# A change to a kernel

A Trainium2 kernel in raw Bass. Each change is traced through the code before it is run; then its result is given, and at the end why.

## The inputs

From the reference program:

~~~python
D_MODEL = 2048
BATCH = 1
SEQ = 512
DEPTH = 1
DEC_BATCH = 8
DEC_SEQ = 8
PAST_LEN = 4096
PAGE_SIZE = 128
D_SSM = D_MODEL // 2
SSM_GROUP_CH = 16
SSM_GROUPS = D_SSM // SSM_GROUP_CH
SSM_STATE = 64
DT_MIN = 1e-3
DT_MAX = 1e-1
D_CONV = D_MODEL // 2
CONV_WIDTH = 3
N_IN = 2 * D_SSM + 4 * D_CONV + 2 * D_MODEL
SPLIT_POINTS = (D_SSM, 2 * D_SSM, 2 * D_SSM + D_CONV, 2 * D_SSM + 2 * D_CONV,
                2 * D_SSM + 3 * D_CONV, 2 * D_SSM + 4 * D_CONV,
                2 * D_SSM + 4 * D_CONV + D_MODEL)
DN_ALPHA = (2 * DEPTH) ** 0.25
DN_BETA = (8 * DEPTH) ** -0.25
LN_EPS = 1e-5
kernel_name = 's5_shortconv_gated_hybrid_step'
_drawn_inputs = setup_inputs
def setup_inputs(seed: int = 0) -> dict:
    key = jax.random.key(seed)
    ks = jax.random.split(key, 24)
    f32 = jnp.float32
    nrm = lambda k, shape, s: jax.random.normal(k, shape, f32) * s
    G, P, GC = SSM_GROUPS, SSM_STATE, SSM_GROUP_CH
    x_prompt = nrm(ks[0], (BATCH, SEQ, D_MODEL), 1.0)
    x_sample = nrm(ks[1], (DEC_BATCH, DEC_SEQ, D_MODEL), 1.0)
    state_ssm_re = nrm(ks[2], (DEPTH, DEC_BATCH, G, P), 0.3)
    state_ssm_im = nrm(ks[3], (DEPTH, DEC_BATCH, G, P), 0.3)
    state_conv = nrm(ks[4], (DEPTH, DEC_BATCH, CONV_WIDTH - 1, D_CONV), 1.0)
    w_in = nrm(ks[5], (DEPTH, D_MODEL, N_IN), D_MODEL ** -0.5)
    ssm_a_re = -0.5 + nrm(ks[6], (DEPTH, G, P), 0.01)
    n_idx = jnp.arange(P, dtype=f32) * math.pi
    ssm_a_im = n_idx + nrm(ks[7], (DEPTH, G, P), 0.01)
    ssm_log_dt = jax.random.uniform(ks[8], (DEPTH, G), f32,
                                    math.log(DT_MIN), math.log(DT_MAX))
    ssm_b_re = nrm(ks[9], (DEPTH, G, P, GC), (2 * GC) ** -0.5)
    ssm_b_im = nrm(ks[10], (DEPTH, G, P, GC), (2 * GC) ** -0.5)
    ssm_c_re = nrm(ks[11], (DEPTH, G, GC, P), P ** -0.5)
    ssm_c_im = nrm(ks[12], (DEPTH, G, GC, P), P ** -0.5)
    ssm_d = nrm(ks[13], (DEPTH, D_SSM), 1.0)
    w_glu = nrm(ks[14], (DEPTH, D_SSM, D_SSM), D_SSM ** -0.5)
    w_out_a = nrm(ks[15], (DEPTH, D_SSM, D_MODEL), DN_BETA * D_SSM ** -0.5)
    conv_w = nrm(ks[16], (DEPTH, CONV_WIDTH, D_CONV), CONV_WIDTH ** -0.5)
    w_out_c = nrm(ks[17], (DEPTH, D_CONV, D_MODEL), DN_BETA * D_CONV ** -0.5)
    w_o = nrm(ks[18], (DEPTH, D_MODEL, D_MODEL), DN_BETA * D_MODEL ** -0.5)
    ln_g = 1.0 + nrm(ks[19], (DEPTH, D_MODEL), 0.01)
    ln_b = nrm(ks[20], (DEPTH, D_MODEL), 0.01)
    return {'x_prompt': x_prompt, 'x_sample': x_sample,
            'state_ssm_re': state_ssm_re, 'state_ssm_im': state_ssm_im,
            'state_conv': state_conv, 'w_in': w_in,
            'ssm_a_re': ssm_a_re, 'ssm_a_im': ssm_a_im, 'ssm_log_dt': ssm_log_dt,
            'ssm_b_re': ssm_b_re, 'ssm_b_im': ssm_b_im,
            'ssm_c_re': ssm_c_re, 'ssm_c_im': ssm_c_im, 'ssm_d': ssm_d,
            'w_glu': w_glu, 'w_out_a': w_out_a, 'conv_w': conv_w,
            'w_out_c': w_out_c, 'w_o': w_o, 'ln_g': ln_g, 'ln_b': ln_b}
def setup_inputs(seed=0):
    import zlib
    import numpy as np
    out = dict(_drawn_inputs(seed))
    spreads = {}
    factors = {'ssm_a_re': 4.312,
     'ssm_c_re': 5.743,
     'ssm_c_im': 5.844,
     'w_glu': 4.853,
     'ln_g': 5.808,
     'ln_b': 5.738}
    for name, (base, spread) in spreads.items():
        noise = np.random.default_rng([zlib.crc32(name.encode()), seed]).standard_normal(out[name].shape)
        drawn = base * np.exp(spread * noise) if base else spread * noise
        out[name] = __import__('jax').numpy.asarray(drawn.astype(out[name].dtype))
    for name, factor in factors.items():
        out[name] = (out[name] * factor).astype(out[name].dtype)
    return out
~~~

## The kernel

This version passes the check below. Parts that the changes do not touch are left out, as marked.

~~~python
import numpy as np
import concourse.bass as bass
import concourse.mybir as mybir
from concourse.alu_op_type import AluOpType as ALU
F32 = mybir.dt.float32
F32R = mybir.dt.float32r
I32 = mybir.dt.int32
ACT = mybir.ActivationFunctionType
P = 128
D_MODEL = 2048
D_SSM = 1024
D_CONV = 1024
SEQ = 512
DEC_B = 8
DEC_T = 8
TOK = SEQ + DEC_B * DEC_T
TH = TOK // 2
KH = 8
KX = D_MODEL // P
NB = D_SSM // P
PAIRS = 32
STATE = 64
GC = 16
FINE = 16
COARSE = SEQ // FINE
SCAN_ENDS = 1 + DEC_B
ALPHA = float(2.0 ** 0.25)
LN_EPS = 1e-5
GELU_C = 0.044715
GELU_S = 2.0 * float(np.sqrt(2.0 / np.pi))
ROT_P = 2 * FINE + 2 * COARSE
C0 = 4 * 2 * 32
H0 = 4 * 2 * DEC_B
HOST_W = C0 + H0 + 1
CONV_W = 3 + 2 * DEC_B
QPAD = SEQ + 2 + DEC_B * (DEC_T + 2)
SETUP = PAIRS + NB * STATE
H_U = 0
H_CONV = H_U + 2 * NB
H_OUTC = H_CONV + 8 * NB
H_GLU = H_OUTC + 3 * KX
H_OUTA = H_GLU + 3 * NB
H_O = H_OUTA + 3 * KX
HALVES = H_O + 2 * KX
S_CONV = NB
S_OUTC = S_CONV + 4 * NB
S_GLU = S_OUTC + 2 * KX
S_OUTA = S_GLU + 2 * NB
S_O = S_OUTA + 2 * KX
POOL_BLOCKS = list(range(2, KX - 1, 3))
DVE_BLOCKS = [n for n in range(KX) if n not in POOL_BLOCKS]
MAGIC = 12582912.0
LOG2E = 1.4426950408889634
LN2_HI = 0.693359375
LN2_LO = -2.12194440e-4
TWO_PI = 2.0 * np.pi
PI_A = 6.28125
PI_B = float(np.float32(np.round((TWO_PI - PI_A) * 2.0 ** 20) / 2.0 ** 20))
PI_C = float(TWO_PI - PI_A - PI_B)
PI_LESS = 3.1415925
U_STORES = 16 * 5
B_STORES = 16 * 4 * NB
CONV_BU, CONV_C = (2, 5, 8, 11), (9, 15)
OUTC_BU, OUTC_C = (2, 4, 6, 8), (8, 11)
CONV_KEEP = (5, 8, 11, 14)
OUTC_KEEP = (5, 7, 9, 11)
class Steps:
    def __init__(self, sem, start=0):
        self.sem, self.base, self.k = sem, start, 0
    def at(self, base):
        self.base, self.k = base, 0
    def mark(self, ins):
        ins.then_inc(self.sem, 1)
        self.k += 1
    def value(self):
        return self.base + self.k
def build(nc, d):
    sb = lambda name, shape, dt=F32: nc.alloc_sbuf_tensor(name, shape, dt)
    sem = nc.alloc_semaphore
# ... lines 80 to 85 left out
    mask2 = sb("mask2", [P, 2])
    scan_mask = sb("scan_mask", [P, TOK])
    ones = sb("ones", [P, P])
# ... lines 89 to 94 left out
        def __init__(self, at):
            self.at = at
# ... lines 97 to 111 left out
    bb = r("bb", [P, NB, 2, STATE])
    bb_hi = r("bb_hi", [P, NB, 2, 2, STATE], F32R)
    bb_lo = r("bb_lo", [P, NB, 2, 2, STATE], F32R)
# ... lines 115 to 117 left out
    rot_all = r("rot_all", [P, PAIRS * ROT_P])
    mag_all = r("mag_all", [P, PAIRS])
    after_setup = r.at
    par3 = r("par3", [P, 3, SETUP])
    b_par = r("b_par", [P, 2, NB * STATE])
    s_dt, s_mag, s_x, s_k, s_f, s_p, s_c, s_s = (r(f"set{i}", [P, SETUP]) for i in range(8))
    s_i = r("s_i", [P, SETUP], I32)
    setup_end = r.at
    r = Region(after_setup)
    table1 = r("table1", [P, 2, TOK])
    bu = [r(f"bu{i}", [P, 2, TOK]) for i in range(2)]
# ... lines 129 to 147 left out
    host_blk = r("host_blk", [P, HOST_W])
# ... lines 149 to 171 left out
    acc = nc.alloc_psum_tensor("acc", [P, 2, 2, 512], F32)
    bu_ps = nc.alloc_psum_tensor("bu_ps", [P, 2, 512], F32)
    y_ps = nc.alloc_psum_tensor("y_ps", [P, 2, 512], F32)
    def halves_of(ps):
        return ps[:, :, 0:TH]
    def two(ap):
        return ap.rearrange("p (t n) -> p t n", t=2)
    u_dram = nc.dram_tensor("u_dram", [NB, P, TOK], F32, kind="Internal").ap()
    u_parts = nc.dram_tensor("u_parts", [NB, 4, 4, 32, TOK], F32, kind="Internal").ap()
    b_parts = nc.dram_tensor("b_parts", [NB, 4, 4, 32, 2 * P], F32, kind="Internal").ap()
    y_dram = nc.dram_tensor("y_dram", [NB, P, TOK], F32, kind="Internal").ap()
    part_dram = nc.dram_tensor("part_dram", [KX, P, TOK], F32, kind="Internal").ap()
    raw_loaded = [sem(f"raw_loaded{i}") for i in range(4)]
    hi_ready = sem("hi_ready")
    lo_ready = sem("lo_ready")
    half_done = sem("half_done")
# ... lines 188 to 191 left out
    par_loaded = sem("par_loaded")
    const_loaded = sem("const_loaded")
    dve_step = sem("dve_step")
    sin_in = sem("sin_in")
    sin_out = sem("sin_out")
    rot_ready = sem("rot_ready")
    u_evac = sem("u_evac")
    u_hi_ready = sem("u_hi_ready")
    u_lo_ready = sem("u_lo_ready")
    bb_ready = sem("bb_ready")
    bb_hi_ready = sem("bb_hi_ready")
    bb_lo_ready = sem("bb_lo_ready")
    b_stored = sem("b_stored")
# ... lines 205 to 262 left out
    ones_ready = sem("ones_ready")
    conv_last = sem("conv_last")
    def load_half(sp, h, slot, first=False):
        src = d["w"][h]
        if not first:
            v = sp.snap(h - 3) if not isinstance(h, int) else h - 3
            sp.wait_ge(lo_ready, v)
        sp.dma_start(w_raw[:, slot, :], src).then_inc(raw_loaded[slot], 16)
    block = nc.Block()
    blk = block.__enter__()
    @blk.sync
    def _(sp):
        for k in range(4):
            sp.dma_start(x_raw[:, k, :], d["xT"][k]).then_inc(x_loaded[k], 16)
            if k == 0:
                load_half(sp, 0, 0, True)
        for k in range(1, 4):
            sp.dma_start(x_raw[:, 4 * k:4 * k + 4, :],
                         d["xT"][4 * k:4 * k + 4].rearrange("k p n -> p k n")).then_inc(x_loaded[3 + k], 16)
            load_half(sp, k, k, True)
        sp.dma_start(par3[:, :, :], d["par3"]).then_inc(par_loaded, 16)
        sp.dma_start(b_par[:, :, :], d["b_par"]).then_inc(par_loaded, 16)
        sp.dma_start(conv_par[:, :, :], d["conv_par"]).then_inc(const_loaded, 16)
        sp.dma_start(mask2[:, :], d["mask2"]).then_inc(const_loaded, 16)
        sp.dma_start(scan_mask[:, :], d["scan_mask"]).then_inc(const_loaded, 16)
        sp.dma_start(ln_par[:, :, :], d["ln_par"]).then_inc(const_loaded, 16)
        def phase_u(i, last):
            for l in range(4):
                load_half(sp, i * 4 + (H_U + l + 4), l)
                if l >= 2:
                    s = l - 2
                    dst = u_dram[i * 2 + s]
                    v = sp.snap(i * 2 + (s + 1)) if not last else i * 2 + s + 1
                    sp.wait_ge(u_evac, v)
                    sp.dma_start(dst, u_stage[s][:, :]).then_inc(u_stored[s], 16)
                    parts = [u_parts[i * 2 + s, :, part] for part in range(4)]
                    sp.wait_ge(u_hi_ready, v)
                    sp.dma_start(parts[0], u_hi[s][:, :].bitcast(F32)).then_inc(u_stored[s], 16)
                    sp.dma_start(parts[2], u_hi[s][:, :].bitcast(F32)).then_inc(u_stored[s], 16)
                    sp.wait_ge(u_lo_ready, v)
                    sp.dma_start(parts[1], u_lo[s][:, :].bitcast(F32)).then_inc(u_stored[s], 16)
                    sp.dma_start(parts[3], u_lo[s][:, :].bitcast(F32)).then_inc(u_stored[s], 16)
        with sp.Fori(0, NB // 2 - 1) as i:
            phase_u(i, False)
        def load_block(b):
            a = (d["host_blk"][b], u_dram[b])
            v = sp.snap(b + 1) if not isinstance(b, int) else b + 1
            sp.wait_ge(y_read, v)
            for dst, src in zip((host_blk[:, :], u_blk[:, :]), a):
                sp.dma_start(dst, src).then_inc(blk_loaded, 16)
        def store_y(b):
            dst = y_dram[b]
            v = sp.snap(b + 1) if not isinstance(b, int) else b + 1
            sp.wait_ge(y_made, v)
            sp.dma_start(dst, y_pre[:, :]).then_inc(y_stored, 16)
        def load_pair(b, j):
            a = (u_parts[b, j].rearrange("q r n -> (q r) n"), b_parts[b, j].rearrange("q r n -> (q r) n"))
            if isinstance(b, int):
                if b * 4 + j >= 2:
                    sp.wait_ge(bu_done, (b * 4 + j) * 2 - 2)
            else:
                sp.wait_ge(bu_done, sp.snap(b * 8 + (2 * j - 2)))
            for dst, src in zip((u_pair[j % 2][:, :], b_pair[j % 2][:, :]), a):
                sp.dma_start(dst.bitcast(F32), src).then_inc(pair_loaded[j % 2], 16)
        sp.wait_ge(u_stored[0], U_STORES)
        load_block(0)
        phase_u(NB // 2 - 1, True)
        sp.wait_ge(const_loaded, 64)
        for part in range(4):
            src, ready = ((bb_hi, bb_hi_ready), (bb_lo, bb_lo_ready))[part // 2]
            sp.wait_ge(ready, 2)
            for b in range(NB):
                sp.dma_start(b_parts[b, :, part], src[:, b].rearrange("p c g n -> p (c g n)").bitcast(F32))\
                  .then_inc(b_stored, 16)
        sp.wait_ge(b_stored, B_STORES)
        load_pair(0, 0)
        load_pair(0, 1)
        for s in range(2):
            sp.wait_ge(u_stored[s], U_STORES * NB // 2)
        with sp.Fori(0, 4) as i:
            for l in range(16):
                load_half(sp, i * 16 + (H_CONV + l + 4), l % 4)
                if l - 1 in CONV_BU:
                    j = CONV_BU.index(l - 1) + 2
                    load_pair(i + j // 4, j % 4)
            load_block(i + 1)
            store_y(i)
        def phase_outc(i, last):
# ... lines 351 to 443 left out
        def x_there(k):
            pe.wait_ge(xl_ready, k + 1)
        def phase_u(i, head):
            for l in range(4):
                if l < 2 and not head:
                    fresh(l, i)
                half(i * 4 + (H_U + l), l, l % 2, xh, xl, (l // 2) * KH, l < 2, l >= 2,
                     per_block=x_there if head and l % 2 == 0 else None)
# ... lines 452 to 536 left out
        def merged_there(k):
            pe.wait_ge(xl_ready, KX + k + 1)
# ... lines 539 to 561 left out
    def _(act):
        act.sem_inc(bu_evac, 1)
        act.sem_inc(h_kept, 2)
        def split(h, slot, n, first=False):
            if first:
                act.wait_ge(raw_loaded[slot], 16)
            else:
                act.wait_ge(raw_loaded[slot], n * 16)
            if not (isinstance(h, int) and h < 2):
                act.wait_ge(half_done, h - 1)
            act.activation(w_hi[slot % 2][:, :], w_raw[:, slot, :], ACT.Copy).then_inc(hi_ready, 1)
        def split_next(i, per, h0, l):
            n = h0 + l + 1
            split(i * per + n, n % 4, i * (per // 4) + (n // 4 + 1))
        def evac_sig(dst, h, par, ready, free=True):
            act.wait_ge(half_done, h + 1)
            ins = act.activation(two(dst), halves_of(acc[:, par]), ACT.Sigmoid)
            ins.then_inc(ready, 1)
        def x_high(k):
            act.wait_ge(x_loaded[k if k < 4 else 3 + k // 4], 16)
            act.activation(xh[:, k, :], x_raw[:, k, :], ACT.Copy).then_inc(xh_ready, 1)
        x_high(0)
        split(0, 0, 1, True)
        for k in range(1, KH):
            x_high(k)
        def phase_u(i, head, sines=False):
            for l in range(4):
                split_next(i, 4, H_U, l)
                if head and l < 2:
                    for k in range(4):
                        x_high(KH + 4 * l + k)
                if sines and l == 1:
                    act.wait_ge(sin_in, 1)
                    act.activation(s_s[:, :], s_x[:, :], ACT.Sin).then_inc(sin_out, 1)
                    act.activation(s_c[:, :], s_x[:, :], ACT.Sin, scale=0.5).then_inc(sin_out, 1)
                if l >= 2:
                    s = l - 2
                    act.wait_ge(half_done, i * 4 + (l + 1))
                    if head:
                        act.wait_ge(xl_ready, KX)
                    else:
                        act.wait_ge(u_stored[s], i * U_STORES)
                    act.activation(two(u_stage[s][:, :]), halves_of(acc[:, s]), ACT.Copy)\
                       .then_inc(u_evac, 1)
                    act.wait_ge(u_evac, i * 2 + (s + 1))
                    act.sem_inc(acc_free[s], 1)
                    act.activation(u_hi[s][:, :], u_stage[s][:, :], ACT.Copy).then_inc(u_hi_ready, 1)
        phase_u(0, True)
        phase_u(1, False, True)
        with act.Fori(2, NB // 2) as i:
            phase_u(i, False)
        act.wait_ge(const_loaded, 64)
        act.wait_ge(bb_ready, 2)
        for g in range(2):
            act.activation(bb_hi[:, :, :, g, :], bb[:, :, :, :], ACT.Copy, scale=mask2[:, g:g + 1])\
               .then_inc(bb_hi_ready, 1)
        def decay(p, j, b):
            act.wait_ge(table_free, p + 1)
            act.activation(rmask[j % 2][:, :], scan_mask[:, :], ACT.Copy,
                           scale=mag_blk[:, j:j + 1]).then_inc(rmask_ready, 1)
        def evac_bu(p, j, c):
            act.wait_ge(bu_done, p * 2 + (c + 1))
            if c == 0:
                act.wait_ge(h_ready, p * 2 + 1)
            act.activation(two(bu[j % 2][:, c, :]), halves_of(bu_ps), ACT.Copy).then_inc(bu_evac, 1)
        def keep_states(p, j):
            act.wait_ge(h_ready, p * 2 + 5)
# ... lines 629 to 631 left out
        def keep_conv(cb):
            act.wait_ge(q_read, cb + 2)
            act.activation(last_conv[:, cb, 0, :], q_pad[:, SEQ:SEQ + 2], ACT.Copy).then_inc(conv_last, 1)
            qs = q_pad[:, SEQ + 2:QPAD].rearrange("p (b t) -> p b t", b=DEC_B)
            act.activation(last_conv[:, cb, 1:, :], qs[:, :, DEC_T:], ACT.Copy).then_inc(conv_last, 1)
# ... lines 637 to 783 left out
    def _(dve):
        own = Steps(dve_step)
        def link(ins):
            own.mark(ins)
            dve.wait_ge(dve_step, own.value())
        def mark(ins):
            own.mark(ins)
        def split(h, slot):
            dve.wait_ge(hi_ready, h + 1)
            dve.tensor_tensor(w_lo[slot % 2][:, :], w_raw[:, slot, :], w_hi[slot % 2][:, :].bitcast(F32),
                              ALU.subtract).then_inc(lo_ready, 1)
        def split_next(i, per, h0, l):
            n = h0 + l + 1
            split(i * per + n, n % 4)
# ... lines 798 to 804 left out
        def x_low(k):
            dve.wait_ge(xh_ready, k + 1)
            dve.tensor_tensor(xl[:, k, :], x_raw[:, k, :], xh[:, k, :].bitcast(F32), ALU.subtract)\
               .then_inc(xl_ready, 1)
        x_low(0)
        split(0, 0)
        for k in range(1, KH):
            x_low(k)
        A_RE, A_IM, LOG_DT = par3[:, 0, :], par3[:, 1, :], par3[:, 2, :]
        def exp_reduce(x):
            link(dve.tensor_scalar(s_k[:, :], x, LOG2E, None, ALU.mult))
            link(dve.tensor_scalar(s_k[:, :], s_k[:, :], MAGIC, None, ALU.add))
            link(dve.tensor_scalar(s_k[:, :], s_k[:, :], MAGIC, None, ALU.subtract))
            link(dve.scalar_tensor_tensor(s_f[:, :], s_k[:, :], -LN2_HI, x, ALU.mult, ALU.add))
            link(dve.scalar_tensor_tensor(s_f[:, :], s_k[:, :], -LN2_LO, s_f[:, :], ALU.mult, ALU.add))
        def exp_series():
            link(dve.tensor_scalar(s_p[:, :], s_f[:, :], 1.0 / 5040, None, ALU.mult))
            for n in (720, 120, 24, 6, 2, 1):
                link(dve.scalar_tensor_tensor(s_p[:, :], s_p[:, :], 1.0 / n, s_f[:, :], ALU.add, ALU.mult))
        def exp_scale(out):
            link(dve.tensor_scalar(s_k[:, :], s_k[:, :], 127.0, None, ALU.add))
            link(dve.tensor_scalar(s_k[:, :], s_k[:, :], 0.0, 255.0, ALU.max, ALU.min))
            link(dve.tensor_copy(s_i[:, :], s_k[:, :]))
            link(dve.tensor_scalar(s_i[:, :], s_i[:, :], 23, None, ALU.logical_shift_left))
            link(dve.scalar_tensor_tensor(out, s_p[:, :], 1.0, s_i[:, :].bitcast(F32), ALU.add, ALU.mult))
        def angles():
            link(dve.tensor_tensor(s_x[:, :], A_IM, s_dt[:, :], ALU.mult))
            link(dve.tensor_scalar(s_k[:, :], s_x[:, :], 1.0 / TWO_PI, None, ALU.mult))
            link(dve.tensor_scalar(s_k[:, :], s_k[:, :], MAGIC, None, ALU.add))
            link(dve.tensor_scalar(s_k[:, :], s_k[:, :], MAGIC, None, ALU.subtract))
            for part in (PI_A, PI_B, PI_C):
                link(dve.scalar_tensor_tensor(s_x[:, :], s_k[:, :], -part, s_x[:, :], ALU.mult, ALU.add))
            dve.tensor_scalar(s_x[:, :], s_x[:, :], -PI_LESS, PI_LESS, ALU.max, ALU.min).then_inc(sin_in, 1)
        def phase_and_lam():
            dve.wait_ge(sin_out, 2)
            link(dve.tensor_tensor(s_c[:, :], s_c[:, :], s_c[:, :], ALU.mult))
            link(dve.tensor_scalar(s_c[:, :], s_c[:, :], -2.0, 1.0, ALU.mult, ALU.add))
            st = slice(0, PAIRS)
            link(dve.tensor_tensor(s_f[:, st], s_c[:, st], s_c[:, st], ALU.mult))
            link(dve.tensor_tensor(s_p[:, st], s_s[:, st], s_s[:, st], ALU.mult))
            link(dve.tensor_tensor(s_f[:, st], s_f[:, st], s_p[:, st], ALU.add))
            link(dve.tensor_scalar(s_f[:, st], s_f[:, st], -0.5, 1.5, ALU.mult, ALU.add))
            link(dve.tensor_tensor(fine(0, 0, 1), s_c[:, st].rearrange("p (b j) -> p b j", j=4).unsqueeze(3),
                                   s_f[:, st].rearrange("p (b j) -> p b j", j=4).unsqueeze(3), ALU.mult))
            link(dve.tensor_tensor(fine(1, 0, 1), s_s[:, st].rearrange("p (b j) -> p b j", j=4).unsqueeze(3),
                                   s_f[:, st].rearrange("p (b j) -> p b j", j=4).unsqueeze(3), ALU.mult))
            link(dve.tensor_copy(mag_all[:, :], s_mag[:, st]))
        rot = rot_all[:, :].rearrange("p (b j w) -> p b j w", j=4, w=ROT_P)
        def fine(c, a, b):
            return rot[:, :, :, c * FINE + a:c * FINE + b]
        def coarse(c, a, b):
            return rot[:, :, :, 2 * FINE + c * COARSE + a:2 * FINE + c * COARSE + b]
        def tmp(t, n):
            return t[:, 0:PAIRS * n].rearrange("p (b j n) -> p b j n", j=4, n=n)
        def turn(out, a, by, n):
            e = lambda x: x.to_broadcast([P, NB, 4, n])
            link(dve.tensor_tensor(tmp(s_f, n), a[0], e(by[0]), ALU.mult))
            link(dve.tensor_tensor(tmp(s_p, n), a[1], e(by[1]), ALU.mult))
            link(dve.tensor_tensor(tmp(s_x, n), a[0], e(by[1]), ALU.mult))
            link(dve.tensor_tensor(tmp(s_k, n), a[1], e(by[0]), ALU.mult))
            link(dve.tensor_tensor(out[0], tmp(s_f, n), tmp(s_p, n), ALU.subtract))
            link(dve.tensor_tensor(out[1], tmp(s_x, n), tmp(s_k, n), ALU.add))
        def fine_table(n):
            turn([fine(c, n, 2 * n) for c in (0, 1)], [fine(c, 0, n) for c in (0, 1)],
                 [fine(c, n - 1, n) for c in (0, 1)], n)
        def coarse_start():
            link(dve.memset(coarse(0, 0, 1), 1.0))
            link(dve.memset(coarse(1, 0, 1), 0.0))
            for c in range(2):
                link(dve.tensor_copy(coarse(c, 1, 2), fine(c, FINE - 1, FINE)))
        def coarse_table(n):
            turn([coarse(c, n, n + 1) for c in (0, 1)], [coarse(c, n - 1, n) for c in (0, 1)],
                 [coarse(c, 1, 2) for c in (0, 1)], 1)
            turn([coarse(c, n + 1, 2 * n) for c in (0, 1)], [coarse(c, 1, n) for c in (0, 1)],
                 [coarse(c, n, n + 1) for c in (0, 1)], n - 1)
        ch = slice(PAIRS, SETUP)
        a_re, a_im = A_RE[:, ch], A_IM[:, ch]
        q_re, q_im, w0, w1 = s_s[:, ch], s_c[:, ch], s_mag[:, ch], s_dt[:, ch]
        def zoh_lam():
            link(dve.tensor_tensor(w1, s_mag[:, ch], s_s[:, ch], ALU.mult))
            link(dve.tensor_tensor(w0, s_mag[:, ch], s_c[:, ch], ALU.mult))
            link(dve.tensor_scalar(w0, w0, 1.0, None, ALU.subtract))
            link(dve.tensor_tensor(s_f[:, ch], a_re, a_re, ALU.mult))
            link(dve.tensor_tensor(s_p[:, ch], a_im, a_im, ALU.mult))
            link(dve.tensor_tensor(s_f[:, ch], s_f[:, ch], s_p[:, ch], ALU.add))
            link(dve.reciprocal(s_f[:, ch], s_f[:, ch]))
        def zoh_q():
            link(dve.tensor_tensor(q_re, w0, a_re, ALU.mult))
            link(dve.tensor_tensor(s_p[:, ch], w1, a_im, ALU.mult))
            link(dve.tensor_tensor(q_re, q_re, s_p[:, ch], ALU.add))
            link(dve.tensor_tensor(q_re, q_re, s_f[:, ch], ALU.mult))
            link(dve.tensor_tensor(q_im, w1, a_re, ALU.mult))
            link(dve.tensor_tensor(s_p[:, ch], w0, a_im, ALU.mult))
            link(dve.tensor_tensor(q_im, q_im, s_p[:, ch], ALU.subtract))
            link(dve.tensor_tensor(q_im, q_im, s_f[:, ch], ALU.mult))
        def zoh_b():
            blocks = lambda x: x.rearrange("p (b s) -> p b s", b=NB)
            for c, (qa, qb, op) in enumerate(((q_re, q_im, ALU.subtract), (q_im, q_re, ALU.add))):
                link(dve.tensor_tensor(w0, qa, b_par[:, 0, :], ALU.mult))
                link(dve.tensor_tensor(w1, qb, b_par[:, 1, :], ALU.mult))
                dve.tensor_tensor(bb[:, :, c, :], blocks(w0), blocks(w1), op).then_inc(bb_ready, 1)
                dve.wait_ge(bb_ready, c + 1)
        for h in range(2 * NB):
            split(h + 1, (h + 1) % 4)
            if h >= 2 and h % 4 >= 2:
                s, n = h % 2, h // 4 * 2 + h % 2
# ... lines 911 to 916 left out
                for k in range(4):
                    x_low(KH + 4 * h + k)
            if h == 2:
                dve.wait_ge(par_loaded, 32)
                exp_reduce(LOG_DT)
            if h == 3:
                exp_series()
                exp_scale(s_dt[:, :])
            if h == 4:
                angles()
                link(dve.tensor_tensor(s_dt[:, :], A_RE, s_dt[:, :], ALU.mult))
            if h == 5:
                exp_reduce(s_dt[:, :])
                exp_series()
            if h == 6:
                exp_scale(s_mag[:, :])
                phase_and_lam()
            if h == 7:
                for n in (1, 2, 4):
                    fine_table(n)
            if h == 8:
                fine_table(8)
                coarse_start()
                for n in (2, 3):
                    turn([coarse(c, n, n + 1) for c in (0, 1)], [coarse(c, n - 1, n) for c in (0, 1)],
                         [coarse(c, 1, 2) for c in (0, 1)], 1)
            if h == 9:
                coarse_table(4)
                coarse_table(8)
            if h == 10:
                coarse_table(16)
                dve.sem_inc(rot_ready, 1)
            if h == 11:
                zoh_lam()
            if h == 12:
                zoh_q()
            if h == 13:
                zoh_b()
                dve.memset(ones[:, :], 1.0).then_inc(ones_ready, 1)
        dve.wait_ge(const_loaded, 64)
        for g in range(2):
            dve.wait_ge(bb_hi_ready, g + 1)
            dve.scalar_tensor_tensor(bb_lo[:, :, :, g, :], bb[:, :, :, :], mask2[:, g:g + 1],
                                     bb_hi[:, :, :, g, :].bitcast(F32), ALU.mult, ALU.subtract)\
               .then_inc(bb_lo_ready, 1)
        q_prompt = q_pad[:, 0:SEQ + 2]
        q_sample = q_pad[:, SEQ + 2:QPAD].rearrange("p (b t) -> p b t", b=DEC_B)
        def spread(t, n):
            return t.unsqueeze(1).to_broadcast([P, 2, n])
# ... lines 966 to 1013 left out
        def free(par):
            dve.sem_inc(acc_free[par], 1)
# ... lines 1016 to 1057 left out
        STEPS_CONV = own.value()
# ... lines 1059 to 1082 left out
        CONV_STEPS = 41
# ... lines 1084 to 1087 left out
        STEPS_OUTC = STEPS_CONV + 4 * CONV_STEPS
        OUTC_STEPS = 14
# ... lines 1090 to 1116 left out
        STEPS_GLU = own.value()
# ... lines 1118 to 1144 left out
        STEPS_OUTA = own.value()
# ... lines 1146 to 1170 left out
        STEPS_O = STEPS_OUTA + KX
# ... lines 1172 to 1230 left out
    def _(pool):
        pool.sem_inc(h_ready, 3)
        pool.sem_inc(h_used, 2)
        def make_table(p, s):
            pool.wait_ge(table_free, p + 1)
            at = p * ROT_P
            f = lambda c: rot_all[:, bass.ds(at + c * FINE, FINE)].unsqueeze(1).to_broadcast([P, COARSE, FINE])
            g = lambda c: rot_all[:, bass.ds(at + (2 * FINE + c * COARSE), COARSE)]\
                .unsqueeze(2).to_broadcast([P, COARSE, FINE])
            grid = lambda x: x.rearrange("p (a b) -> p a b", b=FINE)
            for c, (ga, gb) in enumerate(((0, 1), (1, 0))):
                pool_step.mark(pool.tensor_tensor(grid(table[s][:, c, 0:SEQ]), g(ga), f(0), ALU.mult))
                pool_step.mark(pool.tensor_tensor(grid(t_tmp[:, c, :]), g(gb), f(1), ALU.mult))
                sample = rot_all[:, bass.ds(at + c * FINE, DEC_T)].unsqueeze(1).to_broadcast([P, DEC_B, DEC_T])
                pool_step.mark(pool.tensor_copy(
                    table[s][:, c, SEQ:].rearrange("p (b t) -> p b t", b=DEC_B), sample))
            pool.wait_ge(pool_step.sem, pool_step.value())
            for c, op in enumerate((ALU.subtract, ALU.add)):
                out = table[s][:, c, 0:SEQ]
                pool.tensor_tensor(out, out, t_tmp[:, c, :], op).then_inc(table_ready, 1)
        pool_step = Steps(sem("pool_step"))
        def add_frame(p, j):
            s = j % 2
            pool.wait_ge(prod1_ready, p * 2 + 2)
            pool.tensor_tensor(bu[s][:, 0, :], m1[:, 0, :], m2[:, 1, :], ALU.add).then_inc(v_ready, 1)
            pool.tensor_tensor(bu[s][:, 1, :], m1[:, 1, :], m2[:, 0, :], ALU.subtract).then_inc(v_ready, 1)
        def add_back(p, j):
            s = j % 2
            pool.wait_ge(prod2_ready, p * 2 + 2)
            pool.wait_ge(h_used, p + 1)
            pool.wait_ge(h_kept, p + 1)
            pool.tensor_tensor(hst[s][:, 0, :], bu[s][:, 0, :], m2[:, 1, :], ALU.subtract).then_inc(h_ready, 1)
            pool.tensor_tensor(hst[s][:, 1, :], bu[s][:, 1, :], m2[:, 0, :], ALU.add).then_inc(h_ready, 1)
        def block(p0, k0, last):
            pool_step.at(k0)
            for j in range(4):
                add_frame(p0 + j, j)
                if j < 3:
                    make_table(p0 + (j + 1), (j + 1) % 2)
                add_back(p0 + j, j)
            if not last:
                make_table(p0 + 4, 0)
        pool.wait_ge(rot_ready, 1)
        make_table(0, 0)
        per = 6 * 4
        with pool.Fori(0, NB - 1) as b:
            block(b * 4, b * per + 6, False)
            assert pool_step.k == per
        block((NB - 1) * 4, (NB - 1) * per + 6, True)
        pool.wait_ge(rstd_ready, 1)
        pool_step.at((NB - 1) * per + 6 + 18)
        for n in POOL_BLOCKS:
            pool_step.mark(pool.tensor_tensor(r_all[:, n, :], r_all[:, n, :], rstd[:, :], ALU.mult))
            pool.wait_ge(pool_step.sem, pool_step.value())
            pool.tensor_tensor(r_all[:, n, :], r_all[:, n, :], mean_r[:, :], ALU.subtract).then_inc(norm_pool, 1)
    block.__exit__(None, None, None)
def kernel(x_prompt, x_sample, state_ssm_re, state_ssm_im, state_conv, w_in, ssm_a_re, ssm_a_im,
# ... lines 1288 to 1293 left out
    xT = np.ascontiguousarray(tokens.T).reshape(KX, P, TOK)
# ... lines 1295 to 1302 left out
    def side_by_side(v):
        return [v[n + o][k:k + 1] for n in range(0, len(v), 2) for k in range(2) for o in range(2)]
# ... lines 1305 to 1314 left out
    w = np.concatenate(order, 0)
    def two_layouts(a):
        states = a.reshape(PAIRS, 2 * STATE).T
        channels = np.broadcast_to(a.reshape(NB, 8, 1, STATE), (NB, 8, GC, STATE))
        channels = channels.transpose(1, 2, 0, 3).reshape(P, NB * STATE)
        return np.concatenate([states, channels], 1)
    log_dt = np.broadcast_to(f(ssm_log_dt)[0][:, None], (2 * PAIRS, STATE))
    par3 = np.stack([two_layouts(a) for a in (f(ssm_a_re)[0], f(ssm_a_im)[0], log_dt)], 1)
    def channel_rows(a):
        return a.reshape(NB, 8, STATE, GC).transpose(1, 3, 0, 2).reshape(P, NB * STATE)
    b_par = np.stack([channel_rows(f(ssm_b_re)[0]), channel_rows(f(ssm_b_im)[0])], 1)
    host_blk = np.zeros((NB, P, HOST_W), np.float32)
    cv = host_blk[:, :, 0:C0].reshape(NB, 2, STATE, 4, 2, 2, GC)
    cv = np.zeros((NB, 2, STATE, 4, 2, 2, GC), np.float32)
    for part, src in enumerate((ssm_c_re, ssm_c_im)):
# ... lines 1330 to 1341 left out
    mask2 = (np.arange(P)[:, None] // GC % 2 == np.arange(2)[None]).astype(np.float32)
    starts = np.ones(TOK, np.float32)
    starts[0] = 0
    starts[SEQ::DEC_T] = 0
    scan_mask = np.broadcast_to(starts, (P, TOK))
    arrays = {"w": w, "xT": xT, "par3": par3, "b_par": b_par, "host_blk": host_blk,
              "conv_par": conv_par, "ln_par": ln_par, "mask2": mask2, "scan_mask": scan_mask}
    nc = bacc.Bacc("TRN2", target_bir_lowering=False, num_devices=1, dynamic_dma_scratch_size=1024)
    d, feed = {}, {}
    for name, a in arrays.items():
        a = np.ascontiguousarray(a)
        feed[f"in_{name}"] = a
        d[name] = nc.dram_tensor(f"in_{name}", a.shape, F32, kind="ExternalInput").ap()
    for name, shape in (("outT", [KX, P, TOK]), ("out_state", [P, PAIRS, 2, SCAN_ENDS]),
                        ("out_conv", [P, NB, SCAN_ENDS, 2])):
        d[name] = nc.dram_tensor(name, shape, F32, kind="ExternalOutput").ap()
# ... lines 1358 to 1368 left out
~~~

## The check

Each version is built for the chip and then run in the instruction-level simulator with its race detector on. The run must end, and the outputs must be finite and agree with the reference within bounds. A version can fail by a data race, a semaphore race, a deadlock, NaN or inf, wrong values, a read of memory that it has not written, or a refusal by the build. The simulator fills memory that was never written with NaN and refuses most reads of bytes that still belong to an earlier tile.

## Change 1, to the kernel above

~~~diff
--- before.py
+++ after.py
@@ -118,10 +118,12 @@
     rot_all = r("rot_all", [P, PAIRS * ROT_P])
     mag_all = r("mag_all", [P, PAIRS])
     after_setup = r.at
-    par3 = r("par3", [P, 3, SETUP])
+    a_par = r("a_par", [P, 2, SETUP])
+    log_dt = r("log_dt", [P, PAIRS + NB])
     b_par = r("b_par", [P, 2, NB * STATE])
     s_dt, s_mag, s_x, s_k, s_f, s_p, s_c, s_s = (r(f"set{i}", [P, SETUP]) for i in range(8))
     s_i = r("s_i", [P, SETUP], I32)
+    turn_t = [r(f"turn_t{i}", [P, PAIRS * FINE]) for i in range(2)]
     setup_end = r.at
     r = Region(after_setup)
     table1 = r("table1", [P, 2, TOK])
@@ -181,6 +183,11 @@
     b_parts = nc.dram_tensor("b_parts", [NB, 4, 4, 32, 2 * P], F32, kind="Internal").ap()
     y_dram = nc.dram_tensor("y_dram", [NB, P, TOK], F32, kind="Internal").ap()
     part_dram = nc.dram_tensor("part_dram", [KX, P, TOK], F32, kind="Internal").ap()
+    rot = rot_all[:, :].rearrange("p (b j w) -> p b j w", j=4, w=ROT_P)
+    def fine(c, a, b):
+        return rot[:, :, :, c * FINE + a:c * FINE + b]
+    def coarse(c, a, b):
+        return rot[:, :, :, 2 * FINE + c * COARSE + a:2 * FINE + c * COARSE + b]
     raw_loaded = [sem(f"raw_loaded{i}") for i in range(4)]
     hi_ready = sem("hi_ready")
     lo_ready = sem("lo_ready")
@@ -194,7 +201,7 @@
     dve_step = sem("dve_step")
     sin_in = sem("sin_in")
     sin_out = sem("sin_out")
-    rot_ready = sem("rot_ready")
+    phase_ready = sem("phase_ready")
     u_evac = sem("u_evac")
     u_hi_ready = sem("u_hi_ready")
     u_lo_ready = sem("u_lo_ready")
@@ -280,7 +287,8 @@
             sp.dma_start(x_raw[:, 4 * k:4 * k + 4, :],
                          d["xT"][4 * k:4 * k + 4].rearrange("k p n -> p k n")).then_inc(x_loaded[3 + k], 16)
             load_half(sp, k, k, True)
-        sp.dma_start(par3[:, :, :], d["par3"]).then_inc(par_loaded, 16)
+        sp.dma_start(log_dt[:, :], d["log_dt"]).then_inc(par_loaded, 16)
+        sp.dma_start(a_par[:, :, :], d["a_par"]).then_inc(par_loaded, 16)
         sp.dma_start(b_par[:, :, :], d["b_par"]).then_inc(par_loaded, 16)
         sp.dma_start(conv_par[:, :, :], d["conv_par"]).then_inc(const_loaded, 16)
         sp.dma_start(mask2[:, :], d["mask2"]).then_inc(const_loaded, 16)
@@ -331,12 +339,16 @@
         for part in range(4):
             src, ready = ((bb_hi, bb_hi_ready), (bb_lo, bb_lo_ready))[part // 2]
             sp.wait_ge(ready, 2)
-            for b in range(NB):
+            sp.dma_start(b_parts[0, :, part], src[:, 0].rearrange("p c g n -> p (c g n)").bitcast(F32))\
+              .then_inc(b_stored, 16)
+        sp.wait_ge(b_stored, 16 * 4)
+        load_pair(0, 0)
+        load_pair(0, 1)
+        for part in range(4):
+            src = (bb_hi, bb_lo)[part // 2]
+            for b in range(1, NB):
                 sp.dma_start(b_parts[b, :, part], src[:, b].rearrange("p c g n -> p (c g n)").bitcast(F32))\
                   .then_inc(b_stored, 16)
-        sp.wait_ge(b_stored, B_STORES)
-        load_pair(0, 0)
-        load_pair(0, 1)
         for s in range(2):
             sp.wait_ge(u_stored[s], U_STORES * NB // 2)
         with sp.Fori(0, 4) as i:
@@ -344,6 +356,8 @@
                 load_half(sp, i * 16 + (H_CONV + l + 4), l % 4)
                 if l - 1 in CONV_BU:
                     j = CONV_BU.index(l - 1) + 2
+                    if j == 4:
+                        sp.wait_ge(b_stored, B_STORES)
                     load_pair(i + j // 4, j % 4)
             load_block(i + 1)
             store_y(i)
@@ -810,23 +824,27 @@
         split(0, 0)
         for k in range(1, KH):
             x_low(k)
-        A_RE, A_IM, LOG_DT = par3[:, 0, :], par3[:, 1, :], par3[:, 2, :]
-        def exp_reduce(x):
-            link(dve.tensor_scalar(s_k[:, :], x, LOG2E, None, ALU.mult))
-            link(dve.tensor_scalar(s_k[:, :], s_k[:, :], MAGIC, None, ALU.add))
-            link(dve.tensor_scalar(s_k[:, :], s_k[:, :], MAGIC, None, ALU.subtract))
-            link(dve.scalar_tensor_tensor(s_f[:, :], s_k[:, :], -LN2_HI, x, ALU.mult, ALU.add))
-            link(dve.scalar_tensor_tensor(s_f[:, :], s_k[:, :], -LN2_LO, s_f[:, :], ALU.mult, ALU.add))
-        def exp_series():
-            link(dve.tensor_scalar(s_p[:, :], s_f[:, :], 1.0 / 5040, None, ALU.mult))
-            for n in (720, 120, 24, 6, 2, 1):
-                link(dve.scalar_tensor_tensor(s_p[:, :], s_p[:, :], 1.0 / n, s_f[:, :], ALU.add, ALU.mult))
-        def exp_scale(out):
-            link(dve.tensor_scalar(s_k[:, :], s_k[:, :], 127.0, None, ALU.add))
-            link(dve.tensor_scalar(s_k[:, :], s_k[:, :], 0.0, 255.0, ALU.max, ALU.min))
-            link(dve.tensor_copy(s_i[:, :], s_k[:, :]))
-            link(dve.tensor_scalar(s_i[:, :], s_i[:, :], 23, None, ALU.logical_shift_left))
-            link(dve.scalar_tensor_tensor(out, s_p[:, :], 1.0, s_i[:, :].bitcast(F32), ALU.add, ALU.mult))
+        A_RE, A_IM = a_par[:, 0, :], a_par[:, 1, :]
+        def exp_reduce(x, n):
+            link(dve.tensor_scalar(s_k[:, 0:n], x, LOG2E, None, ALU.mult))
+            link(dve.tensor_scalar(s_k[:, 0:n], s_k[:, 0:n], MAGIC, None, ALU.add))
+            link(dve.tensor_scalar(s_k[:, 0:n], s_k[:, 0:n], MAGIC, None, ALU.subtract))
+            link(dve.scalar_tensor_tensor(s_f[:, 0:n], s_k[:, 0:n], -LN2_HI, x, ALU.mult, ALU.add))
+            link(dve.scalar_tensor_tensor(s_f[:, 0:n], s_k[:, 0:n], -LN2_LO, s_f[:, 0:n], ALU.mult, ALU.add))
+        def exp_series(n):
+            link(dve.tensor_scalar(s_p[:, 0:n], s_f[:, 0:n], 1.0 / 5040, None, ALU.mult))
+            for m in (720, 120, 24, 6, 2, 1):
+                link(dve.scalar_tensor_tensor(s_p[:, 0:n], s_p[:, 0:n], 1.0 / m, s_f[:, 0:n], ALU.add, ALU.mult))
+        def exp_scale(out, n):
+            link(dve.tensor_scalar(s_k[:, 0:n], s_k[:, 0:n], 127.0, None, ALU.add))
+            link(dve.tensor_scalar(s_k[:, 0:n], s_k[:, 0:n], 0.0, 255.0, ALU.max, ALU.min))
+            link(dve.tensor_copy(s_i[:, 0:n], s_k[:, 0:n]))
+            link(dve.tensor_scalar(s_i[:, 0:n], s_i[:, 0:n], 23, None, ALU.logical_shift_left))
+            link(dve.scalar_tensor_tensor(out, s_p[:, 0:n], 1.0, s_i[:, 0:n].bitcast(F32), ALU.add, ALU.mult))
+        def spread_dt():
+            link(dve.tensor_copy(s_dt[:, 0:PAIRS], log_dt[:, 0:PAIRS]))
+            link(dve.tensor_copy(s_dt[:, PAIRS:].rearrange("p (b s) -> p b s", b=NB),
+                                 log_dt[:, PAIRS:].unsqueeze(2).to_broadcast([P, NB, STATE])))
         def angles():
             link(dve.tensor_tensor(s_x[:, :], A_IM, s_dt[:, :], ALU.mult))
             link(dve.tensor_scalar(s_k[:, :], s_x[:, :], 1.0 / TWO_PI, None, ALU.mult))
@@ -848,35 +866,8 @@
                                    s_f[:, st].rearrange("p (b j) -> p b j", j=4).unsqueeze(3), ALU.mult))
             link(dve.tensor_tensor(fine(1, 0, 1), s_s[:, st].rearrange("p (b j) -> p b j", j=4).unsqueeze(3),
                                    s_f[:, st].rearrange("p (b j) -> p b j", j=4).unsqueeze(3), ALU.mult))
+            dve.sem_inc(phase_ready, 1)
             link(dve.tensor_copy(mag_all[:, :], s_mag[:, st]))
-        rot = rot_all[:, :].rearrange("p (b j w) -> p b j w", j=4, w=ROT_P)
-        def fine(c, a, b):
-            return rot[:, :, :, c * FINE + a:c * FINE + b]
-        def coarse(c, a, b):
-            return rot[:, :, :, 2 * FINE + c * COARSE + a:2 * FINE + c * COARSE + b]
-        def tmp(t, n):
-            return t[:, 0:PAIRS * n].rearrange("p (b j n) -> p b j n", j=4, n=n)
-        def turn(out, a, by, n):
-            e = lambda x: x.to_broadcast([P, NB, 4, n])
-            link(dve.tensor_tensor(tmp(s_f, n), a[0], e(by[0]), ALU.mult))
-            link(dve.tensor_tensor(tmp(s_p, n), a[1], e(by[1]), ALU.mult))
-            link(dve.tensor_tensor(tmp(s_x, n), a[0], e(by[1]), ALU.mult))
-            link(dve.tensor_tensor(tmp(s_k, n), a[1], e(by[0]), ALU.mult))
-            link(dve.tensor_tensor(out[0], tmp(s_f, n), tmp(s_p, n), ALU.subtract))
-            link(dve.tensor_tensor(out[1], tmp(s_x, n), tmp(s_k, n), ALU.add))
-        def fine_table(n):
-            turn([fine(c, n, 2 * n) for c in (0, 1)], [fine(c, 0, n) for c in (0, 1)],
-                 [fine(c, n - 1, n) for c in (0, 1)], n)
-        def coarse_start():
-            link(dve.memset(coarse(0, 0, 1), 1.0))
-            link(dve.memset(coarse(1, 0, 1), 0.0))
-            for c in range(2):
-                link(dve.tensor_copy(coarse(c, 1, 2), fine(c, FINE - 1, FINE)))
-        def coarse_table(n):
-            turn([coarse(c, n, n + 1) for c in (0, 1)], [coarse(c, n - 1, n) for c in (0, 1)],
-                 [coarse(c, 1, 2) for c in (0, 1)], 1)
-            turn([coarse(c, n + 1, 2 * n) for c in (0, 1)], [coarse(c, 1, n) for c in (0, 1)],
-                 [coarse(c, n, n + 1) for c in (0, 1)], n - 1)
         ch = slice(PAIRS, SETUP)
         a_re, a_im = A_RE[:, ch], A_IM[:, ch]
         q_re, q_im, w0, w1 = s_s[:, ch], s_c[:, ch], s_mag[:, ch], s_dt[:, ch]
@@ -887,16 +878,13 @@
             link(dve.tensor_tensor(s_f[:, ch], a_re, a_re, ALU.mult))
             link(dve.tensor_tensor(s_p[:, ch], a_im, a_im, ALU.mult))
             link(dve.tensor_tensor(s_f[:, ch], s_f[:, ch], s_p[:, ch], ALU.add))
+        def zoh_abs():
             link(dve.reciprocal(s_f[:, ch], s_f[:, ch]))
-        def zoh_q():
-            link(dve.tensor_tensor(q_re, w0, a_re, ALU.mult))
-            link(dve.tensor_tensor(s_p[:, ch], w1, a_im, ALU.mult))
-            link(dve.tensor_tensor(q_re, q_re, s_p[:, ch], ALU.add))
-            link(dve.tensor_tensor(q_re, q_re, s_f[:, ch], ALU.mult))
-            link(dve.tensor_tensor(q_im, w1, a_re, ALU.mult))
-            link(dve.tensor_tensor(s_p[:, ch], w0, a_im, ALU.mult))
-            link(dve.tensor_tensor(q_im, q_im, s_p[:, ch], ALU.subtract))
-            link(dve.tensor_tensor(q_im, q_im, s_f[:, ch], ALU.mult))
+        def zoh_q(q, x, y, op):
+            link(dve.tensor_tensor(q, x, a_re, ALU.mult))
+            link(dve.tensor_tensor(s_p[:, ch], y, a_im, ALU.mult))
+            link(dve.tensor_tensor(q, q, s_p[:, ch], op))
+            link(dve.tensor_tensor(q, q, s_f[:, ch], ALU.mult))
         def zoh_b():
             blocks = lambda x: x.rearrange("p (b s) -> p b s", b=NB)
             for c, (qa, qb, op) in enumerate(((q_re, q_im, ALU.subtract), (q_im, q_re, ALU.add))):
@@ -904,6 +892,13 @@
                 link(dve.tensor_tensor(w1, qb, b_par[:, 1, :], ALU.mult))
                 dve.tensor_tensor(bb[:, :, c, :], blocks(w0), blocks(w1), op).then_inc(bb_ready, 1)
                 dve.wait_ge(bb_ready, c + 1)
+        def bb_low():
+            dve.wait_ge(const_loaded, 64)
+            for g in range(2):
+                dve.wait_ge(bb_hi_ready, g + 1)
+                dve.scalar_tensor_tensor(bb_lo[:, :, :, g, :], bb[:, :, :, :], mask2[:, g:g + 1],
+                                         bb_hi[:, :, :, g, :].bitcast(F32), ALU.mult, ALU.subtract)\
+                   .then_inc(bb_lo_ready, 1)
         for h in range(2 * NB):
             split(h + 1, (h + 1) % 4)
             if h >= 2 and h % 4 >= 2:
@@ -917,48 +912,36 @@
                 for k in range(4):
                     x_low(KH + 4 * h + k)
             if h == 2:
-                dve.wait_ge(par_loaded, 32)
-                exp_reduce(LOG_DT)
+                dve.wait_ge(par_loaded, 48)
+                n = PAIRS + NB
+                exp_reduce(log_dt[:, :], n)
+                exp_series(n)
+                exp_scale(log_dt[:, :], n)
+                spread_dt()
             if h == 3:
-                exp_series()
-                exp_scale(s_dt[:, :])
+                angles()
             if h == 4:
-                angles()
                 link(dve.tensor_tensor(s_dt[:, :], A_RE, s_dt[:, :], ALU.mult))
+                exp_reduce(s_dt[:, :], SETUP)
             if h == 5:
-                exp_reduce(s_dt[:, :])
-                exp_series()
+                exp_series(SETUP)
             if h == 6:
-                exp_scale(s_mag[:, :])
+                exp_scale(s_mag[:, :], SETUP)
+            if h == 7:
                 phase_and_lam()
-            if h == 7:
-                for n in (1, 2, 4):
-                    fine_table(n)
             if h == 8:
-                fine_table(8)
-                coarse_start()
-                for n in (2, 3):
-                    turn([coarse(c, n, n + 1) for c in (0, 1)], [coarse(c, n - 1, n) for c in (0, 1)],
-                         [coarse(c, 1, 2) for c in (0, 1)], 1)
+                zoh_lam()
             if h == 9:
-                coarse_table(4)
-                coarse_table(8)
+                zoh_abs()
             if h == 10:
-                coarse_table(16)
-                dve.sem_inc(rot_ready, 1)
+                zoh_q(q_re, w0, w1, ALU.add)
             if h == 11:
-                zoh_lam()
+                zoh_q(q_im, w1, w0, ALU.subtract)
             if h == 12:
-                zoh_q()
+                zoh_b()
             if h == 13:
-                zoh_b()
-                dve.memset(ones[:, :], 1.0).then_inc(ones_ready, 1)
-        dve.wait_ge(const_loaded, 64)
-        for g in range(2):
-            dve.wait_ge(bb_hi_ready, g + 1)
-            dve.scalar_tensor_tensor(bb_lo[:, :, :, g, :], bb[:, :, :, :], mask2[:, g:g + 1],
-                                     bb_hi[:, :, :, g, :].bitcast(F32), ALU.mult, ALU.subtract)\
-               .then_inc(bb_lo_ready, 1)
+                bb_low()
+        dve.memset(ones[:, :], 1.0).then_inc(ones_ready, 1)
         q_prompt = q_pad[:, 0:SEQ + 2]
         q_sample = q_pad[:, SEQ + 2:QPAD].rearrange("p (b t) -> p b t", b=DEC_B)
         def spread(t, n):
@@ -1249,6 +1232,32 @@
                 out = table[s][:, c, 0:SEQ]
                 pool.tensor_tensor(out, out, t_tmp[:, c, :], op).then_inc(table_ready, 1)
         pool_step = Steps(sem("pool_step"))
+        def step(ins):
+            pool_step.mark(ins)
+            pool.wait_ge(pool_step.sem, pool_step.value())
+        def tmp(t, n):
+            return t[:, 0:PAIRS * n].rearrange("p (b j n) -> p b j n", j=4, n=n)
+        def turn(out, a, by, n):
+            e = lambda x: x.to_broadcast([P, NB, 4, n])
+            step(pool.tensor_tensor(tmp(turn_t[0], n), a[0], e(by[0]), ALU.mult))
+            step(pool.tensor_tensor(tmp(turn_t[1], n), a[1], e(by[1]), ALU.mult))
+            step(pool.tensor_tensor(tmp(s_x, n), a[0], e(by[1]), ALU.mult))
+            step(pool.tensor_tensor(tmp(s_k, n), a[1], e(by[0]), ALU.mult))
+            step(pool.tensor_tensor(out[0], tmp(turn_t[0], n), tmp(turn_t[1], n), ALU.subtract))
+            step(pool.tensor_tensor(out[1], tmp(s_x, n), tmp(s_k, n), ALU.add))
+        def fine_table(n):
+            turn([fine(c, n, 2 * n) for c in (0, 1)], [fine(c, 0, n) for c in (0, 1)],
+                 [fine(c, n - 1, n) for c in (0, 1)], n)
+        def coarse_start():
+            step(pool.memset(coarse(0, 0, 1), 1.0))
+            step(pool.memset(coarse(1, 0, 1), 0.0))
+            for c in range(2):
+                step(pool.tensor_copy(coarse(c, 1, 2), fine(c, FINE - 1, FINE)))
+        def coarse_table(n):
+            turn([coarse(c, n, n + 1) for c in (0, 1)], [coarse(c, n - 1, n) for c in (0, 1)],
+                 [coarse(c, 1, 2) for c in (0, 1)], 1)
+            turn([coarse(c, n + 1, 2 * n) for c in (0, 1)], [coarse(c, 1, n) for c in (0, 1)],
+                 [coarse(c, n, n + 1) for c in (0, 1)], n - 1)
         def add_frame(p, j):
             s = j % 2
             pool.wait_ge(prod1_ready, p * 2 + 2)
@@ -1270,15 +1279,24 @@
                 add_back(p0 + j, j)
             if not last:
                 make_table(p0 + 4, 0)
-        pool.wait_ge(rot_ready, 1)
+        pool.wait_ge(phase_ready, 1)
+        for n in (1, 2, 4, 8):
+            fine_table(n)
+        coarse_start()
+        for n in (2, 3):
+            turn([coarse(c, n, n + 1) for c in (0, 1)], [coarse(c, n - 1, n) for c in (0, 1)],
+                 [coarse(c, 1, 2) for c in (0, 1)], 1)
+        for n in (4, 8, 16):
+            coarse_table(n)
         make_table(0, 0)
         per = 6 * 4
+        tables_start = pool_step.value()
         with pool.Fori(0, NB - 1) as b:
-            block(b * 4, b * per + 6, False)
+            block(b * 4, b * per + tables_start, False)
             assert pool_step.k == per
-        block((NB - 1) * 4, (NB - 1) * per + 6, True)
+        block((NB - 1) * 4, (NB - 1) * per + tables_start, True)
         pool.wait_ge(rstd_ready, 1)
-        pool_step.at((NB - 1) * per + 6 + 18)
+        pool_step.at((NB - 1) * per + tables_start + 18)
         for n in POOL_BLOCKS:
             pool_step.mark(pool.tensor_tensor(r_all[:, n, :], r_all[:, n, :], rstd[:, :], ALU.mult))
             pool.wait_ge(pool_step.sem, pool_step.value())
@@ -1318,8 +1336,10 @@
         channels = np.broadcast_to(a.reshape(NB, 8, 1, STATE), (NB, 8, GC, STATE))
         channels = channels.transpose(1, 2, 0, 3).reshape(P, NB * STATE)
         return np.concatenate([states, channels], 1)
-    log_dt = np.broadcast_to(f(ssm_log_dt)[0][:, None], (2 * PAIRS, STATE))
-    par3 = np.stack([two_layouts(a) for a in (f(ssm_a_re)[0], f(ssm_a_im)[0], log_dt)], 1)
+    a_par = np.stack([two_layouts(f(a)[0]) for a in (ssm_a_re, ssm_a_im)], 1)
+    log_dt = f(ssm_log_dt)[0]
+    log_dt = np.concatenate([np.repeat(log_dt.reshape(PAIRS, 2), STATE, 1).T,
+                             np.repeat(log_dt.reshape(NB, 8), GC, 1).T], 1)
     def channel_rows(a):
         return a.reshape(NB, 8, STATE, GC).transpose(1, 3, 0, 2).reshape(P, NB * STATE)
     b_par = np.stack([channel_rows(f(ssm_b_re)[0]), channel_rows(f(ssm_b_im)[0])], 1)
@@ -1344,7 +1364,7 @@
     starts[0] = 0
     starts[SEQ::DEC_T] = 0
     scan_mask = np.broadcast_to(starts, (P, TOK))
-    arrays = {"w": w, "xT": xT, "par3": par3, "b_par": b_par, "host_blk": host_blk,
+    arrays = {"w": w, "xT": xT, "a_par": a_par, "log_dt": log_dt, "b_par": b_par, "host_blk": host_blk,
               "conv_par": conv_par, "ln_par": ln_par, "mask2": mask2, "scan_mask": scan_mask}
     nc = bacc.Bacc("TRN2", target_bir_lowering=False, num_devices=1, dynamic_dma_scratch_size=1024)
     d, feed = {}, {}
~~~

### Trace

**1. Hunks in order.**
- Setup region: `par3` (1632 floats) becomes `a_par` (1088) and `log_dt` (40). `turn_t` adds 2 x 512. `setup_end` moves up by 520 floats.
- `rot`, `fine` and `coarse` move to the outer scope. `rot_ready` becomes `phase_ready`.
- SP: three loads on `par_loaded`. Block 0 of `b_parts` is stored first, then pairs 0 and 1 are loaded, then blocks 1 to 7 are stored. `B_STORES` is waited for at `j == 4`.
- DVE: the exp helpers take a width, and `spread_dt` is new. The table helpers leave, and `phase_ready` is raised in `phase_and_lam`. zoh is split up, and `bb_low` moves into the `h` loop at `h == 13`. The `ones` memset moves behind the loop.
- Pool: `step`, `turn` and the tables, using `turn_t`, `s_x` and `s_k`. `tables_start` replaces 6.
- Host: `a_par` and `log_dt` arrays.

**2. Parameter loads.** Do all bytes land before DVE reads them? Three DMAs of 16 give 48, and DVE has `dve.wait_ge(par_loaded, 48)`. That is the full total, so no partial completion can meet it. Destination `log_dt[:, :]` is [128, 40]. On the host, `np.repeat(log_dt.reshape(32, 2), 64, 1).T` is [128, 32] and `np.repeat(log_dt.reshape(8, 8), 16, 1).T` is [128, 8], together [128, 40]. Row p of the second holds group 8b + p//16, the same as `two_layouts`. This closes.

**3. Exp on 40 columns.** `exp_reduce`, `exp_series` and `exp_scale` write columns 0 to 39 of `s_k`, `s_f`, `s_p` and `s_i` before reading them, each through `link`. `exp_scale(log_dt[:, :], n)` overwrites `x` after its last read in the reduction. `spread_dt` fills `s_dt` columns 0:32 and 32:544 as 8 x 64. `angles` then reads all 544, all of them written.

**4. Stores of `b_parts`.** Can load_pair(0, ·) see unstored bytes? Four DMAs of 16 precede `sp.wait_ge(b_stored, 16 * 4)`, and no other increment is in flight, so 64 means landed. The remaining 28 DMAs bring 448, and 64 + 448 = 512 = `B_STORES`. The first load of block i + 1 has index 2, so j = 4, and is preceded by the new wait. Pairs 2 and 3 of block 0 (j = 2, 3) need only block 0. This is ordered.

**5. Pool scratch against DVE.** After `phase_ready`, does DVE still touch `s_x` or `s_k`? `zoh_lam`, `zoh_abs`, `zoh_q` and `zoh_b` use `s_mag`, `s_s`, `s_c`, `s_dt`, `s_f`, `s_p` and `b_par`, never those two. ACT's reads of `s_x` end before `sin_out` 2, which DVE waits for before it raises `phase_ready`. `fine(c, 0, 1)` is written with `link`, so both writes are complete at the `sem_inc`. Largest scratch: n = 15 gives 480 floats of 512 or 544. Within Pool, every op of `turn` and `coarse_start` is followed by its wait. Operands are SBUF fp32, which is legal for GpSimd.

**6. Aliases of the region.** `table1` starts at offset 0, `bu0` at 1152 and `bu1` at 2304, ending at 3456. `s_x` begins at 1088 + 40 + 1024 + 2·544 = 3240, so `bu1` covers its start. Is ACT's copy into `bu1` ordered after Pool's turns? `h_ready` is seeded with 3, so `evac_bu(1, 0)` gets no order from it. The route would be DVE's wait for `table_ready` in to_frame, whose body is left out, as are the placements between `bu` and `host_blk`. No finding can rest there.

**7. Pool counts.** There are 12 turns (4 fine, 2 single, 6 in `coarse_table`) of 6 steps, plus 4 in `coarse_start`, giving 76. `make_table(0, 0)` adds 6, so `tables_start` = 82. Block b starts at 24b + 82, and the last block adds 18. This is the old scheme shifted by 76.

**8. `bb_low` inside the loop.** Loop trip h begins with `split(h + 1, (h + 1) % 4)`:
- h = 0 splits half 1, so lo_ready reaches 2.
- h = 7 splits half 8, so lo_ready reaches 9.
- h = 12 splits half 13 and runs `zoh_b`, so bb_ready reaches 2.
- h = 13 splits half 14, so lo_ready reaches 15, and then runs `bb_low`.

In `bb_low`, `dve.wait_ge(bb_hi_ready, g + 1)` needs 1. Half 15 is split only in trip 14, behind that wait.

**9. Who raises `bb_hi_ready`, and when?** Only ACT does, in the loop after `act.wait_ge(bb_ready, 2)`, which stands behind `phase_u(0)`, `phase_u(1)` and `with act.Fori(2, NB // 2)`. So i = 2 and i = 3 must both finish. In i = 3:
- l = 2: `split(15)` waits for half_done 14. The copy then waits for half_done 15, which is half 14. Its lo part exists (lo_ready 15).
- l = 3: `split(16)` waits for half_done 15, which is met. Then comes `act.wait_ge(half_done, i * 4 + (l + 1))` = 16, so half 15 must be finished on PE.

**10. Can PE finish half 15 without trip 14?** The body of `half` is left out. Is the count seeded, so that 16 means an earlier half? The printed ACT split of h reuses `w_hi[slot % 2]` under `half_done >= h - 1`, the count once half h - 2 is done, and `evac_sig` of h waits for h + 1. Both match an unseeded count, so 16 is half 15. That half multiplies both split parts, and its `w_lo[1]` comes only from DVE's `split(15, 3)`. Until then `w_lo[1]` holds half 13's low part. `lo_ready` stays at 15.

The ring is therefore: DVE at h = 13 waits for ACT's `bb_hi`. ACT waits for half 15. PE waits for the low part of half 15. DVE issues that only in trip 14. The old code had the `bb_hi_ready` wait after the whole loop, with splits 15 and 16 already issued, so the ring did not exist.

**11. Could timing open it?** ACT's stream is sequential, and the `bb_hi` activations cannot pass its waits. DVE cannot issue `split(15)` past its own wait. SP does not feed `bb_hi_ready` or `lo_ready`. No schedule frees it. Pool's table building plays no part.

**12. Weighing.** Steps 2 to 5 and 7 close. Step 6 stays undecided on unseen lines and concerns accesses behind the block of step 9. The wait cycle of steps 8 to 10 is met on every schedule, in the input projection, before any pair is loaded. The forecast is a hang, with DVE stopped on `bb_hi_ready` >= 1 and ACT on `half_done` >= 16.

Verdict before the run: it deadlocks (chance of passing: 4 in 100).

### Result

The version deadlocked.

~~~text
DeadlockException: Deadlock detected!
simulate(): machine quiescent with 45 timeline(s) still parked — deadlock:
  core 0 I-1554: parked on SemWait { wait: SyncWait { sync_type: semaphore, id: 105, ant_name: Some("lo_ready"), wait_mode: sem_ge_reg, wait_value: None, wait_reg: Some("PE_tmp_1551") }, receive_overhead_ns: 29 }
  core 0 I-1571: parke
~~~

## Trying a fix

Steps 8 to 10 found it: the message parks `PE_tmp_1551` on `lo_ready`, register value not shown, text cut after I-1571. A repair must issue splits 15 and 16 before `bb_low()`; calling it behind the loop does so without stalling half 16.

~~~diff
--- before.py
+++ after.py
@@ -940,6 +940,5 @@
             if h == 12:
                 zoh_b()
-            if h == 13:
-                bb_low()
+        bb_low()
         dve.memset(ones[:, :], 1.0).then_inc(ones_ready, 1)
         q_prompt = q_pad[:, 0:SEQ + 2]
~~~

Both splits and the last `u_lo` now precede the wait for `bb_hi_ready`, so PE can finish half 15 and ACT can reach its `bb_hi` loop. No count changes. The remaining risk is a fault the hang hid: Pool's `s_x` lies partly under `bu1`, and its ordering before `evac_bu(1, 0)` rests on left-out lines. DVE's `table_ready` wait likely supplies it, so a pass is favoured. Chance of passing: 84 in 100.

The patched version passed the check.

The pass bears out the cycle; the patched version was not run on a chip. The patch cures it, but gives up the early place of `bb_low()`. The try says a repair "must issue splits 15 and 16", which is too strict: split 15 alone breaks the printed ring, so trip 14 behind `split(15, 3)` is another place, untested. That the last `u_lo` precedes the wait rests on left-out lines.

## Why change 1 failed

Each engine's stream is issued in order, so a wait blocks every producer behind it in that stream. The Trainium skill's page "Trainium Architecture — The Big Picture" gives each engine its own instruction stream and program counter. Before change 1 the `bb_hi_ready` wait stood after the whole DVE loop, which protected these lines. The Trainium skill's hang page names an unsatisfiable set of waits as a cause of a hang, so a chip would hang too (not run).

The trace in hindsight. Steps 8 to 10 decided it. The recount gives the same values there, as it does for 76 and 82 pool steps, 512 for `b_stored` and offset 3240 for `s_x`.

Step 10 rested on the left-out body of `half` for PE's use of `w_lo`. The wait on `lo_ready` in the message and the pass of the patched version support it. The values at which step 12 parks DVE and ACT are not printed.

Step 6 left the overlap of `bu1` and `s_x` open. The patched version keeps that layout and passes with the race detector on, so the simulator reports no race there; the ordering lines remain unseen.

To carry over. When a wait is moved earlier in one engine's stream, list what that engine produces only after the new place, and check that the engine which raises the semaphore needs none of it first, through a third engine included.
